# A change to a kernel

A Trainium2 kernel in Tile for eight cores. Each change is traced through the code before it is run; then its result is given, and at the end why.

## The reference

~~~python
import jax, jax.numpy as jnp
from jax import lax
import numpy as np
D_MODEL = 1024
BATCH = 1
SEQ = 128
DEPTH = 1
DEC_BATCH = 1
DEC_SEQ = 1024
PAST_LEN = 128
GRID_W = 64
CHUNK = 128
D_G = 1024
G_HEADS = 8
G_DIM = D_G // G_HEADS
D_RNN = 1024
LRU_HEADS = 16
LRU_DIM = D_RNN // LRU_HEADS
CONV_W = 4
CONV_PAD_L = 2
LRU_C = 8.0
D_FF = 4 * D_MODEL
N_MOD = 6
EPS = 1e-6
SPLITS = [D_G, 2 * D_G, 2 * D_G + D_RNN, 2 * D_G + 2 * D_RNN, 2 * D_G + 2 * D_RNN + D_MODEL]
IN_COLS = 2 * D_G + 2 * D_RNN + 2 * D_MODEL
kernel_name = "hybrid_gmlp_rglru_diffusion_step"
def _rmsnorm(x, g):
    xf = x.astype(jnp.float32)
    y = xf * lax.rsqrt(jnp.mean(xf * xf, axis=-1, keepdims=True) + EPS)
    return (y * g.astype(jnp.float32)).astype(x.dtype)
def _centred_dwconv(x, w, b):
    L = x.shape[1]
    xp = jnp.pad(x, ((0, 0), (CONV_PAD_L, CONV_W - 1 - CONV_PAD_L), (0, 0)))
    y = xp[:, 0:L] * w[0]
    for k in range(1, CONV_W):
        y = y + xp[:, k:k + L] * w[k]
    return y + b
def _lru_combine(e1, e2):
    a1, b1 = e1
    a2, b2 = e2
    return a1 * a2, a2 * b1 + b2
def _scan_dir(a, bx, h0, reverse):
    a_cum, h_zero = lax.associative_scan(_lru_combine, (a, bx), axis=1, reverse=reverse)
    return h_zero + a_cum * h0[:, None, :]
def _sgu(u, v, g_sgu, w_sp, b_sp):
    B, L, _ = v.shape
    vn = _rmsnorm(v, g_sgu).reshape(B, L // CHUNK, CHUNK, G_HEADS, G_DIM)
    s = jnp.einsum('gqp,bnpgc->bnqgc', w_sp, vn) + b_sp.T[None, None, :, :, None]
    return u * s.reshape(B, L, D_G)
def _rglru(xr, h0_f, h0_b, conv_w, conv_b, w_ra, b_ra, w_ri, b_ri, lam):
    B, L, _ = xr.shape
    xc = _centred_dwconv(xr, conv_w, conv_b)
    xh = xc.reshape(B, L, LRU_HEADS, LRU_DIM)
    r = jax.nn.sigmoid((jnp.einsum('blhi,dhij->bldhj', xh, w_ra).reshape(B, L, 2, D_RNN) + b_ra).astype(jnp.float32))
    ig = jax.nn.sigmoid((jnp.einsum('blhi,dhij->bldhj', xh, w_ri).reshape(B, L, 2, D_RNN) + b_ri).astype(jnp.float32))
    log_a = -LRU_C * r * jax.nn.softplus(-lam.astype(jnp.float32))
    a = jnp.exp(log_a)
    bx = jnp.sqrt(jnp.maximum(-jnp.expm1(2.0 * log_a), 1e-12)) * ig * xc.astype(jnp.float32)[:, :, None, :]
    h_f = _scan_dir(a[:, :, 0], bx[:, :, 0], h0_f, False)
    h_b = _scan_dir(a[:, :, 1], bx[:, :, 1], h0_b, True)
    return h_f + h_b, h_f[:, -1], h_b[:, 0]
def _layer(x, c_vec, h0_f, h0_b, p):
    mod = (jax.nn.silu(c_vec) @ p['w_ada'] + p['b_ada'])[:, None, :]
    sh1, sc1, g1, sh2, sc2, g2 = jnp.split(mod, N_MOD, axis=-1)
    h = _rmsnorm(x, p['g_pre_mix']) * (1.0 + sc1) + sh1
    z = h @ p['w_in']
    u, v, xr, gr, ga, gb = jnp.split(z, SPLITS, axis=-1)
    y_g = _sgu(jax.nn.gelu(u), jax.nn.gelu(v), p['g_sgu'], p['w_sp'], p['b_sp'])
    h_rnn, hf, hb = _rglru(xr, h0_f, h0_b, p['conv_w'], p['conv_b'], p['w_ra'], p['b_ra'],
                           p['w_ri'], p['b_ri'], p['lam'])
    y_r = h_rnn.astype(x.dtype) * jax.nn.gelu(gr)
    merged = jax.nn.sigmoid(ga) * (y_g @ p['w_br_g']) + jax.nn.sigmoid(gb) * (y_r @ p['w_br_r'])
    x = x + g1 * _rmsnorm(merged @ p['w_out'], p['g_post_mix'])
    h = _rmsnorm(x, p['g_pre_mlp']) * (1.0 + sc2) + sh2
    f = jnp.square(jax.nn.relu(h @ p['w_ff1'])) @ p['w_ff2']
    x = x + g2 * _rmsnorm(f, p['g_post_mlp'])
    return x, hf, hb
def setup_float32(seed: int = 0) -> dict:
    key = jax.random.key(0)
    ks = jax.random.split(key, 32)
    nrm = lambda k, s, sc: jax.random.normal(k, s, jnp.float32) * sc
    p_lam = jax.random.uniform(ks[20], (DEPTH, 2, D_RNN), jnp.float32, 0.9, 0.999)
    return {
        'x_prompt': nrm(ks[0], (BATCH, SEQ, D_MODEL), 1.0),
        'x_sample': nrm(ks[1], (DEC_BATCH, DEC_SEQ, D_MODEL), 1.0),
        'state_lru': nrm(ks[2], (DEC_BATCH, DEPTH, 2, D_RNN), 0.5),
        'c': nrm(ks[3], (DEC_BATCH, D_MODEL), 1.0),
        'c_ctx': nrm(ks[4], (D_MODEL,), 1.0),
        'w_ada': nrm(ks[5], (DEPTH, D_MODEL, N_MOD * D_MODEL), 0.5 * D_MODEL ** -0.5),
        'b_ada': nrm(ks[6], (DEPTH, N_MOD * D_MODEL), 0.01),
        'g_pre_mix': 1.0 + nrm(ks[7], (DEPTH, D_MODEL), 0.05),
        'g_post_mix': 1.0 + nrm(ks[8], (DEPTH, D_MODEL), 0.05),
        'g_pre_mlp': 1.0 + nrm(ks[9], (DEPTH, D_MODEL), 0.05),
        'g_post_mlp': 1.0 + nrm(ks[10], (DEPTH, D_MODEL), 0.05),
        'w_in': nrm(ks[11], (DEPTH, D_MODEL, IN_COLS), D_MODEL ** -0.5),
        'g_sgu': 1.0 + nrm(ks[12], (DEPTH, D_G), 0.05),
        'w_sp': nrm(ks[13], (DEPTH, G_HEADS, CHUNK, CHUNK), CHUNK ** -0.5),
        'b_sp': 1.0 + nrm(ks[14], (DEPTH, G_HEADS, CHUNK), 0.05),
        'conv_w': nrm(ks[15], (DEPTH, CONV_W, D_RNN), CONV_W ** -0.5),
        'conv_b': nrm(ks[16], (DEPTH, D_RNN), 0.01),
        'w_ra': nrm(ks[17], (DEPTH, 2, LRU_HEADS, LRU_DIM, LRU_DIM), LRU_DIM ** -0.5),
        'b_ra': nrm(ks[18], (DEPTH, 2, D_RNN), 0.1),
        'w_ri': nrm(ks[19], (DEPTH, 2, LRU_HEADS, LRU_DIM, LRU_DIM), LRU_DIM ** -0.5),
        'b_ri': nrm(ks[21], (DEPTH, 2, D_RNN), 0.1),
        'lam': jnp.log(p_lam) - jnp.log1p(-p_lam),
        'w_br_g': nrm(ks[22], (DEPTH, D_G, D_MODEL), D_G ** -0.5),
        'w_br_r': nrm(ks[23], (DEPTH, D_RNN, D_MODEL), D_RNN ** -0.5),
        'w_out': nrm(ks[24], (DEPTH, D_MODEL, D_MODEL), D_MODEL ** -0.5),
        'w_ff1': nrm(ks[25], (DEPTH, D_MODEL, D_FF), D_MODEL ** -0.5),
        'w_ff2': nrm(ks[26], (DEPTH, D_FF, D_MODEL), D_FF ** -0.5),
    }
def reference_float32(x_prompt, x_sample, state_lru, c, c_ctx, w_ada, b_ada, g_pre_mix, g_post_mix,
              g_pre_mlp, g_post_mlp, w_in, g_sgu, w_sp, b_sp, conv_w, conv_b, w_ra, b_ra,
              w_ri, b_ri, lam, w_br_g, w_br_r, w_out, w_ff1, w_ff2):
    y_prompt = x_prompt
    y_sample = x_sample
    B_ctx = x_prompt.shape[0]
    zeros_h = jnp.zeros((B_ctx, D_RNN), jnp.float32)
    ctx_states = []
    for l in range(DEPTH):
        p = {
            'w_ada': w_ada[l], 'b_ada': b_ada[l], 'g_pre_mix': g_pre_mix[l], 'g_post_mix': g_post_mix[l],
            'g_pre_mlp': g_pre_mlp[l], 'g_post_mlp': g_post_mlp[l], 'w_in': w_in[l], 'g_sgu': g_sgu[l],
            'w_sp': w_sp[l], 'b_sp': b_sp[l], 'conv_w': conv_w[l], 'conv_b': conv_b[l],
            'w_ra': w_ra[l], 'b_ra': b_ra[l], 'w_ri': w_ri[l], 'b_ri': b_ri[l], 'lam': lam[l],
            'w_br_g': w_br_g[l], 'w_br_r': w_br_r[l], 'w_out': w_out[l],
            'w_ff1': w_ff1[l], 'w_ff2': w_ff2[l],
        }
        y_prompt, hf, hb = _layer(y_prompt, c_ctx[None, :], zeros_h, zeros_h, p)
        ctx_states.append(jnp.stack([hf, hb], axis=1).astype(x_prompt.dtype))
        h0 = state_lru[:, l].astype(jnp.float32)
        y_sample, _, _ = _layer(y_sample, c, h0[:, 0], h0[:, 1], p)
    new_state_lru = jnp.stack(ctx_states, axis=1)
    return (y_prompt, y_sample, new_state_lru)
_drawn_inputs = setup_float32
def setup_float32(seed=0):
    import zlib
    import numpy as np
    out = dict(_drawn_inputs(seed))
    spreads = {}
    factors = {'state_lru': 7.429,
     'g_post_mix': 4.33,
     'g_pre_mlp': 3.628,
     'g_post_mlp': 4.108,
     'g_sgu': 7.947,
     'b_sp': 8.0,
     'b_ra': 2.868}
    for name, (base, spread) in spreads.items():
        noise = np.random.default_rng([zlib.crc32(name.encode()), seed]).standard_normal(out[name].shape)
        drawn = base * np.exp(spread * noise) if base else spread * noise
        out[name] = __import__('jax').numpy.asarray(drawn.astype(out[name].dtype))
    for name, factor in factors.items():
        out[name] = (out[name] * factor).astype(out[name].dtype)
    return out
def setup_inputs():
    return {k: jnp.asarray(v).astype(jnp.bfloat16) for k, v in setup_float32(0).items()}
def reference(**inputs):
    out = reference_float32(**{k: v.astype(jnp.float32) for k, v in inputs.items()})
    return jax.tree.map(lambda v: v.astype(jnp.bfloat16), out)
~~~

## The kernel

This version passes the check below. Parts that the changes do not touch are left out, as marked.

~~~python
from contextlib import ExitStack
from concourse import mybir, bass
from concourse.libnrt import PhysicalAddress, get_dma_mask_from_physical, logical_to_physical_core_id
from concourse.masks import make_identity
BF = mybir.dt.bfloat16
F32 = mybir.dt.float32
AF = mybir.ActivationFunctionType
OP = mybir.AluOpType
ET = mybir.EngineType
AX = ("core_a", "core_b", "hbm")
EPS = 1e-6
def input_shard_spec():
    return {
        "x_prompt": (None, AX, None),
        "x_sample": (None, AX, None),
        "c": (None, AX),
        "c_ctx": (AX,),
        "w_ada": (None, AX, None),
        "state_lru": (None, None, None, AX),
        "g_sgu": (None, AX),
        "w_sp": (None, AX, None, None),
        "b_sp": (None, AX, None),
# ... lines 23 to 32 left out
def kernel(tc, ins, outs):
    nc = tc.nc
    P = 128
    NO = 144
    NH = (64, 80)
    HL = ((0, 64), (64, 144))
    FL = ((0, 96), (96, 144))
    SYNC = mybir.DependencyInfo(mybir.DependencyClass.Sync, mybir.DependencyReason.DATA)
    xp, xsamp = ins["x_prompt"][0], ins["x_sample"][0]
    out_p, out_s, out_st = outs[0][0], outs[1][0], outs[2][0, 0]
    with ExitStack() as es:
        cst = es.enter_context(tc.sbuf_pool(name="cst", bufs=1))
        big = es.enter_context(tc.sbuf_pool(name="big", bufs=1))
        ps = es.enter_context(tc.psum_pool(name="ps", bufs=1))
        def zbank(dt=F32, name="zb"):
            return ps.tile([P, 512 if dt == F32 else 1024], dt, name=name, tag="z", bufs=6)
        def sbank(shape, dt=F32, name="sbk"):
            return ps.tile(shape, dt, name=name, tag="s", bufs=2)
        xh = big.tile([P, 4, 8, 256], BF, name="xh", tag="xt")
        xhpr = cst.tile([P, 8, P], BF, name="xhpr")
        ss_all = cst.tile([P, 8, 9], F32, name="ss_all")
        ag_all = [cst.tile([P, 8, NO], BF, name=f"ag_all{j}") for j in range(2)]
        yg_all = cst.tile([P, 8, NO], BF, name="yg_all")
        yr_all = cst.tile([P, 8, NO], BF, name="yr_all")
        h2p = [cst.tile([P, 8, n], BF, name=f"h2p{i}") for i, n in enumerate(NH)]
        fr = [cst.tile([P, 8, hi - lo], BF, name=f"fr{i}") for i, (lo, hi) in enumerate(FL)]
        st_all = cst.tile([2, 8, P], BF, name="st_all")
        tok_all = cst.tile([P, 8, 1], F32, name="tok_all")
        wbr2 = [big.tile([P, 8, 1024], BF, name=f"wb{i}") for i in range(2)]
        wbg, wbr = wbr2
        mod1_all = wbr[:, :, 0:64].bitcast(F32)
        mod2_all = wbr[:, :, 64:192].bitcast(F32)
# ... lines 65 to 70 left out
        def allgather(dst, src, sem, pat="R p f -> S p R f"):
            inc = cc.remote_dma_broadcast_einops(dst[:], src[:], remote_sem=sem, repeat=pat)
            cc.wait_inc(sem, inc, acquire=[dst[:]])
        def alltoall(dst, src, sem, pat="R p S f -> S p R f"):
            inc = cc.remote_dma_broadcast_einops(dst[:], src[:], remote_sem=sem, rearrange=pat)
            cc.wait_inc(sem, inc, acquire=[dst[:]])
        def arms():
            for arm in tc.SwitchCoreId([ET.Pool], n=128):
                me = arm.logical % 8
                def target(r):
                    pd = logical_to_physical_core_id(arm.logical - me + r, arm.node_id_4 & 1, trn_type="TRN2")
                    pa = PhysicalAddress.from_phys(pd)
                    return dict(pid=pa.pnc, routing_id=pa.rid, dma_engine_mask=get_dma_mask_from_physical(arm.pa.phys, pd))
                yield me, target
        def to_partner(dst, src, sem, **kw):
            for me, target in arms():
                cc.remote_dma(dst[:], src, remote_sem=sem, **kw, **target(me ^ 1))
            cc.wait_inc(sem, 16, acquire=[dst[:]])
        chain = []
        def bigload(out, in_, depth=3, after=None):
            d = nc.sync.dma_start(out=out, in_=in_)
            if len(chain) >= depth:
                tc.add_manual_dep(d.ins, chain[-depth].ins.name, SYNC, reason="load depth")
            if after is not None:
                tc.add_manual_dep(d.ins, after.ins.name, SYNC, reason="leave the queues to the exchange")
            chain.append(d)
        U, V, XR, GR, GA, GB = range(6)
        rvb = cst.tile([56, P], BF, name="rvb")
        rv2 = cst.tile([12, P], BF, name="rv2")
        cvb = cst.tile([P, 1], BF, name="cvb")
        rv3 = cst.tile([24, P], BF, name="rv3", tag="rvb")
        cT = cst.tile([P, 2], BF, name="cT")
        wada = ins["w_ada"][0]
        ada1 = [big.tile([P, 1024], BF, name=f"ada1{m}", tag=f"w{6 + m}") for m in range(2)]
        xo_row = big.tile([P, 1024], BF, name="xo_row", tag="th2")
        xo_pr = big.tile([P, P], BF, name="xo_pr", tag="th3")
        epst = cst.tile([P, 1], F32, name="epst")
        nc.vector.memset(epst[:], EPS)
        warm = cst.tile([P, 1], F32, name="warm")
# ... lines 110 to 117 left out
        win = [big.tile([P, 8, P], BF, name=f"win{m}", tag=f"w{m}") for m in range(6)]
        def load_w(m, after=None):
            bigload(win[m][:], wsrc[:, :, bass.ds(pid * 128 + m * 1024, 128)], after=after)
# ... lines 121 to 126 left out
        ada2 = big.tile([P, 4096], BF, name="ada2", tag="ada2")
        def load_br(t, nm):
            src = ins[nm][0].rearrange("(k p) n -> p k n", p=P)
            for h in range(4):
                bigload(t[:, 2 * h:2 * h + 2], src[:, 2 * h:2 * h + 2])
# ... lines 132 to 148 left out
        ident = cst.tile([P, P], BF, name="ident")
        make_identity(nc, ident[:])
        ones = cst.tile([P, P], BF, name="ones")
        nc.vector.memset(ones[:], 1.0)
        mhalf = cst.tile([P, 16], F32, name="mhalf")
        nc.vector.memset(mhalf[:], -0.5)
        quart = cst.tile([P, 1], F32, name="quart")
        nc.vector.memset(quart[:], 0.25)
        wblk = cst.tile([P, 4, P], BF, name="wblk")
        nc.vector.memset(wblk[:], 0.0)
        rowt = cst.tile([P, 256], BF, name="rowt")
        nc.vector.memset(rowt[:], 0.0)
        xrb = big.tile([P, 1158], BF, name="xrb", tag="xrb")
# ... lines 162 to 164 left out
        blk = big.tile([P, P], F32, name="blk", tag="L3")
# ... lines 166 to 171 left out
        thc = cst.tile([P, 2], F32, name="thc")
        tch = cst.tile([P, 2], F32, name="tch")
        scT = cst.tile([P, 2], BF, name="scT")
        ssx = cst.tile([P, 2], F32, name="ssx")
        sxp = cst.tile([P, 2], F32, name="sxp")
        rsx = cst.tile([P, 2], F32, name="rsx")
        junk = big.tile([P, 1024], BF, name="junk", tag="L5")
        xhr = big.tile([P, 1024], BF, name="xhr", tag="L0")
        xhp = big.tile([P, P], BF, name="xhp", tag="L1")
# ... lines 181 to 192 left out
        v1 = cst.tile([P, 56], F32, name="v1")
        cs = cst.tile([P, 2], F32, name="cs")
        ncs = cst.tile([P, 2], F32, name="ncs")
        def modpart(w, n, dst):
            for t in range(n):
                nc.tensor.matmul(dst[:, 2 * t:2 * t + 2], lhsT=w(t), rhs=scT[:], start=True, stop=True, skip_group_check=True)
        def keep_warm(n):
            wps = zbank()
            for _ in range(n):
                nc.tensor.matmul(wps[:, 0:P], lhsT=ident[:], rhs=ones[:], start=True, stop=True)
        xhs = big.tile([P, 4, 256], BF, name="xhs", tag="L2")
        xhps = big.tile([P, P], BF, name="xhps", tag="gu")
        xo = big.tile([P, 8, NO], BF, name="xo")
        def rows_T(rows, dst, after, between={}):
            tps = []
            for j in range(4):
                tps.append(zbank(BF))
                for kk in range(2):
                    nc.tensor.transpose(tps[j][:, 128 * kk:128 * kk + 128], rows[:, 256 * j + 128 * kk:256 * j + 128 * kk + 128], ident[:])
                if j in between:
                    between[j]()
            for j in range(4):
                d = (nc.scalar.copy if j >= 2 else nc.vector.tensor_copy)(
                    dst(j), tps[j][:, 0:256].rearrange("p (k t) -> p k t", t=128))
                after(j, d)
        def prompt_T(pr):
            tpp = zbank(BF)[:, 0:P]
            nc.tensor.transpose(tpp, pr[:], ident[:])
            return tpp.rearrange("p (r k) -> p k r", k=8)
        pm1 = zbank()
        m1p = cst.tile([P, 32], F32, name="m1p", tag="mp")
        def early_mod(h):
            for t in range(8 * h, 8 * h + 8):
                nc.tensor.matmul(pm1[:, 2 * t:2 * t + 2], lhsT=ada1[h][:, 128 * (t - 8 * h):128 * (t - 8 * h) + 128], rhs=scT[:],
                                 start=True, stop=True, skip_group_check=True)
        def send_piece(j, d):
            if j == 0:
                nc.vector.tensor_copy(m1p[:], pm1[:, 0:32])
                allgather(mod1_all, m1p, sems[0])
            allgather(xh[:, j], xhs[:, j], sems[(1, 15, 17, 18)[j]])
            if j == 0:
                nc.vector.scalar_tensor_tensor(junk[:, 0:128], xo_pr[:], 1.0 / 1024, xo_pr[:], OP.mult, OP.mult, accum_out=sxp[:, 0:1])
# ... lines 235 to 252 left out
        v2 = cst.tile([P, 35], F32, name="v2")
        lamt = cst.tile([P, 2], F32, name="lamt")
        convw, convb = v2[:, 24:28], v2[:, 28:29]
        hS = big.tile([P, 8, 1152], BF, name="hS", tag="hS")
        A1 = cst.tile([P, 8, 2], F32, name="A1")
        m1 = cst.tile([P, 16, 2], F32, name="m1", tag="ms")
        def modsum(dst, src, o):
            nc.vector.tensor_reduce(dst.rearrange("p n c -> p (n c)"), src.rearrange("p r n -> p n r"), mybir.AxisListType.X, OP.add)
            nc.vector.tensor_tensor(dst, dst, v1[:, o:o + dst.shape[1]].unsqueeze(2).broadcast_to(list(dst.shape)), OP.add)
        modsum(m1[:], mod1_all, 0)
        nc.vector.scalar_tensor_tensor(A1[:], m1[:, 8:16], 1.0, v1[:, 48:56].unsqueeze(2).broadcast_to([P, 8, 2]), OP.add, OP.mult)
        def modulate(j):
            for kk in range(2):
                k = 2 * j + kk
                dst, src = hS[:, k, 0:1024].rearrange("p (r t) -> p r t", t=128), xh[:, j, :, 128 * kk:128 * kk + 128]
                if kk and j < 2:
                    nc.scalar.activation(dst, src, AF.Identity, scale=A1[:, k, 0:1], bias=m1[:, k, 0:1])
                else:
                    nc.vector.tensor_scalar(dst, src, A1[:, k, 0:1], m1[:, k, 0:1], OP.mult, OP.add)
        def modulate_prompt(k, eng):
            dst = hS[:, k, 1024:1152].rearrange("p (r t) -> p r t", t=16)
            src = xhpr[:, :, 16 * k:16 * k + 16]
            if eng is nc.scalar:
                nc.scalar.activation(dst, src, AF.Identity, scale=A1[:, k, 1:2], bias=m1[:, k, 1:2])
            else:
                eng.tensor_scalar(dst, src, A1[:, k, 1:2], m1[:, k, 1:2], OP.mult, OP.add)
        PIECES = ((0, 512), (512, 1024), (1024, 1152))
        def zpiece(m, lo, hi):
            zp = zbank()
            for k in range(8):
                nc.tensor.matmul(zp[:, 0:hi - lo], lhsT=win[m][:, k, :], rhs=hS[:, k, lo:hi], start=(k == 0), stop=(k == 7))
            return zp
        W = 1155
        xr_ps = {}
        def xr_mm(j):
            for i, (lo, hi) in enumerate(PIECES[0:2]):
                if j == 0:
                    xr_ps[i] = zbank()
                for k in (2 * j, 2 * j + 1):
                    nc.tensor.matmul(xr_ps[i][:, 0:hi - lo], lhsT=win[XR][:, k, :], rhs=hS[:, k, lo:hi], start=(k == 0), stop=(k == 7))
        def xr_ev(j):
            lo, hi = PIECES[j]
            off = 2 + lo if lo < 1024 else 1029
            (nc.scalar.copy if j == 1 else nc.vector.tensor_copy)(xrb[:, off:off + hi - lo], xr_ps[j][:, 0:hi - lo])
        gv = big.tile([P, 9, P], BF, name="gv", tag="gv")
        gsq = big.tile([P, 9, P], BF, name="gsq", tag="gsq")
        ssv = cst.tile([P, 9], F32, name="ssv")
        v_ps = {}
        def v_mm(c):
            c0 = c // 4 * 4
            if c == c0:
                v_ps[c0] = zbank()
            for k in range(8):
                nc.tensor.matmul(v_ps[c0][:, 128 * (c - c0):128 * (c - c0) + 128], lhsT=hS[:, k, 128 * c:128 * c + 128],
                                 rhs=win[V][:, k, :], start=(k == 0), stop=(k == 7))
        def v_ev(c0, c1):
            nc.scalar.activation(gv[:, c0:c1], v_ps[c0][:, 0:128 * (c1 - c0)].rearrange("p (c f) -> p c f", f=P), AF.Gelu_apprx_tanh)
        dg = cst.tile([P, 4, P], BF, name="dg")
        hb = cst.tile([P, 4], F32, name="hb")
        sp = cst.tile([P, 8], F32, name="sp")
        def small_consts():
            nc.vector.tensor_copy(v2[:, 24:28], tpv2[:, 0:4])
            nc.vector.tensor_copy(v2[:, 29:35], tpv2[:, 4:10])
            nc.vector.tensor_copy(lamt[:], tpv2[:, 10:12])
            lam = lamt[:]
            nc.vector.tensor_scalar(sp[:, 0:2], lam, -1.0, None, OP.mult)
            nc.vector.tensor_tensor(sp[:, 2:4], lam, sp[:, 0:2], OP.min)
            nc.vector.tensor_scalar(hb[:], v2[:, 29:33], 0.5, None, OP.mult)
        def softplus():
            nc.scalar.activation(sp[:, 4:6], sp[:, 2:4], AF.Exp)
            nc.scalar.activation(sp[:, 6:8], sp[:, 4:6], AF.Ln, bias=1.0)
            nc.scalar.activation(warm[:], epst[:], AF.Gelu_apprx_tanh)
        def decay_consts():
            nc.vector.tensor_copy(v2[:, 28:29], cvb[:])
            nc.vector.scalar_tensor_tensor(cs[:], sp[:, 0:2], 0.0, sp[:, 6:8], OP.max, OP.add)
            nc.vector.tensor_scalar(ncs[:], cs[:], -4.0, None, OP.mult)
            nc.vector.tensor_scalar(cs[:], cs[:], -8.0, None, OP.mult)
        xsq = big.tile([P, 8, NH[0]], BF, name="xsq", tag="L4")
        s1 = big.tile([P, NH[0]], F32, name="s1", tag="rl")
        wsp = cst.tile([P, P], BF, name="wsp", tag="wsp")
# ... lines 333 to 335 left out
        for j in range(4):
            modulate(j)
            xr_mm(j)
            if j == 0:
# ... lines 340 to 342 left out
                for k in range(4):
                    nc.gpsimd.tensor_scalar(dg[:, k], ident[:], convw[:, k:k + 1], None, OP.mult)
                nc.gpsimd.dma_start(out=wsp[:], in_=ins["w_sp"][0, 0])
                nc.gpsimd.dma_start(out=rowt[0:1, 0:128], in_=ins["b_sp"][0])
                nc.gpsimd.dma_start(out=rowt[0:1, 128:256], in_=ins["g_sgu"][:, :])
            if j == 1:
                softplus()
# ... lines 350 to 353 left out
        xc = big.tile([P, W], BF, name="xc", tag="xc")
        GP = ((0, 511), (511, 1023), (1023, W))
        def conv(j):
            lo, hi = GP[j]
            zp = zbank()
            for k in range(4):
                nc.tensor.matmul(zp[:, 0:hi - lo], lhsT=dg[:, k], rhs=xrb[:, lo + k:hi + k], start=(k == 0), stop=(k == 3))
            if j == 1:
                nc.scalar.activation(xc[:, lo:hi], zp[:, 0:hi - lo], AF.Identity, bias=convb)
            else:
                nc.vector.tensor_scalar(xc[:, lo:hi], zp[:, 0:hi - lo], convb, None, OP.add)
        th = [big.tile([P, W], F32, name=f"th{g}", tag=f"L{2 + g}") for g in range(2)]
        th += [big.tile([P, W], BF, name=f"th{g}", tag=f"th{g}") for g in (2, 3)]
        def gate(g, j):
            lo, hi = GP[j]
            gp = zbank()
            nc.tensor.matmul(gp[:, 0:hi - lo], lhsT=wblk[:, g, :], rhs=xc[:, lo:hi], start=True, stop=True)
            nc.scalar.activation(th[g][:, lo:hi], gp[:, 0:hi - lo], AF.Tanh, bias=hb[:, g:g + 1], scale=0.5)
        conv(0)
# ... lines 373 to 375 left out
        for k in range(8):
            modulate_prompt(k, nc.vector if k % 2 else nc.gpsimd)
        gate(0, 0)
        gate(1, 0)
# ... lines 380 to 389 left out
        v_ev(8, 9)
        nc.scalar.activation(xsq[:], xo[:, :, 0:NH[0]], AF.Square)
        v_mm(4)
        v_mm(5)
# ... lines 394 to 397 left out
        tpw = sbank([P, P], BF, "tpw")
        nc.tensor.transpose(tpw[:], wsp[:], ident[:])
        wspT = cst.tile([P, P], BF, name="wspT")
        nc.vector.tensor_copy(wspT[:], tpw[:])
        gps = sbank([P, P], name="gps")
        nc.tensor.matmul(gps[:], lhsT=ones[:], rhs=rowt[:, 128:256], start=True, stop=True)
        gbc = cst.tile([P, P], BF, name="gbc", tag="wsp")
        nc.vector.tensor_copy(gbc[:], gps[:])
# ... lines 406 to 408 left out
        v_ev(4, 8)
        s1_ps = sbank([P, NH[0]], name="s1_ps")
        for k in range(8):
            nc.tensor.matmul(s1_ps[:], lhsT=ones[:], rhs=xsq[:, k], start=(k == 0), stop=(k == 7))
        nc.vector.tensor_copy(s1[:], s1_ps[:])
        pm2 = sbank([P, 64], name="pm2")
        modpart(lambda t: ada2[:, 128 * t:128 * t + 128], 32, pm2)
        m2p = cst.tile([P, 64], F32, name="m2p", tag="mp")
# ... lines 417 to 419 left out
        vn = big.tile([P, 9, P], BF, name="vn", tag="vn")
        nc.gpsimd.tensor_tensor(vn[:], gv[:], gbc[:].unsqueeze(1).broadcast_to([P, 9, P]), OP.mult)
        nc.vector.tensor_copy(m2p[:], pm2[:])
        allgather(mod2_all, m2p, sems[3])
        for d in range(2):
            nc.vector.scalar_tensor_tensor(th[2 + d][:], th[2 + d][:], 1.0, xc[:], OP.add, OP.mult)
        av = [big.tile([P, W], F32, name=f"av{d}", tag=f"L{d}") for d in range(2)]
        ty = [big.tile([P, W], F32, name=f"ty{d}", tag=f"L{4 + d}") for d in range(2)]
        ag = [big.tile([P, 8, NO], BF, name=f"ag{j}", tag=f"ag{j}") for j in range(2)]
        yg = big.tile([P, 8, NO], BF, name="yg", tag="yg")
        yr = big.tile([P, 8, NO], BF, name="yr", tag="yr")
        gu = big.tile([P, 1152], BF, name="gu", tag="gu")
        def slots(t, lo, hi):
            return t[:, lo // 128:hi // 128, 0:128] if lo < 1024 else t[:, :, 128:144]
        def pview(ap, lo):
            return ap.rearrange("p (s t) -> p s t", t=128 if lo < 1024 else 16)
        for d in range(2):
            nc.scalar.activation(ty[d][:], th[d][:], AF.Exp, bias=cs[:, d:d + 1], scale=cs[:, d:d + 1])
        for d in range(2):
            nc.scalar.activation(av[d][:], th[d][:], AF.Exp, bias=ncs[:, d:d + 1], scale=ncs[:, d:d + 1])
        sq = big.tile([P, 2, W], BF, name="sq", tag="xt")
        ggr = big.tile([P, 1152], BF, name="ggr", tag="ggr")
        for d in range(2):
            nc.scalar.activation(sq[:, d], ty[d][:], AF.Sqrt, scale=-0.25, bias=quart[:])
        u_ps = []
        def raw_u(idx):
            lo, hi = PIECES[idx]
            zp = zpiece(U, lo, hi)
            u_ps.append((lo, hi, zp))
        raw_u(0)
        raw_u(1)
        raw_u(2)
        ga_ps = [zpiece(GA, lo, hi) for lo, hi in PIECES]
        rv = cst.tile([P, 9], F32, name="rv")
        nc.vector.tensor_reduce(rv[:], ss_all[:].rearrange("p r c -> p c r"), mybir.AxisListType.X, OP.add)
        nc.vector.tensor_scalar(rv[:], rv[:], 1.0 / 1024, EPS, OP.mult, OP.add)
        nc.gpsimd.tensor_tensor(rv[:], rv[:], mhalf[:, 0:9], OP.pow)
        tpv3 = sbank([P, 24], BF, "tpv3")
        nc.tensor.transpose(tpv3[:], rv3[:], ident[0:24, 0:24])
        nc.vector.tensor_scalar(v2[:, 0:8], tpv3[:, 0:8], 0.5, None, OP.mult)
        nc.vector.tensor_copy(v2[:, 8:24], tpv3[:, 8:24])
        nc.vector.tensor_scalar(v1[:, 32:40], v1[:, 32:40], 1.0, None, OP.add)
        for lo, hi, zp in u_ps:
            nc.vector.tensor_copy(gu[:, lo:hi], zp[:, 0:hi - lo])
        for c in range(9):
            nc.vector.tensor_scalar(vn[:, c], vn[:, c], rv[:, c:c + 1], None, OP.mult)
        M4 = big.tile([P, 4, 64], F32, name="M4", tag="ggr")
        M2 = cst.tile([P, 32, 2], F32, name="M2", tag="ms")
        nc.gpsimd.tensor_tensor(M4[:], mod2_all[:, 0:4], mod2_all[:, 4:8], OP.add)
        nc.gpsimd.tensor_tensor(M4[:, 0:2], M4[:, 0:2], M4[:, 2:4], OP.add)
        nc.gpsimd.tensor_tensor(M4[:, 0], M4[:, 0], M4[:, 1], OP.add)
        nc.gpsimd.tensor_tensor(M2[:], M4[:, 0].rearrange("p (n c) -> p n c", c=2), v1[:, 16:48].unsqueeze(2).broadcast_to([P, 32, 2]), OP.add)
        worder = (6, 7, XR, V, U, GA, GR, GB)
        wout = [big.tile([P, 1024], BF, name=f"wout{k}", tag=f"w{k}") for k in worder[:4]]
        srco = ins["w_out"][0].rearrange("(k p) n -> p k n", p=P)
        for k in range(4):
            bigload(wout[k][:], srco[:, k])
        ff1 = big.tile([P, 8, 2048], BF, name="ff1")
        src1 = ins["w_ff1"][0].rearrange("(k p) n -> p k n", p=P)
        bigload(ff1[:, 0], src1[:, 0])
        load_br(wbr, "w_br_r")
        coef = cst.tile([P, 3, 8, 2], F32, name="coef")
        def vecb(o):
            return v2[:, o:o + 8].unsqueeze(2).broadcast_to([P, 8, 2])
        for q, o, g in ((0, 0, 0), (1, 16, 8), (2, 24, 16)):
            nc.gpsimd.tensor_tensor(coef[:, q], M2[:, o:o + 8], vecb(g), OP.mult)
        def spatial(idx):
            lo, hi = PIECES[idx]
            c0, c1 = lo // 128, hi // 128
            n = c1 - c0
            zp = zbank()
            nc.tensor.matmul(zp[:, 0:128 * n], lhsT=ones[:], rhs=rowt[:, 0:128].unsqueeze(1).broadcast_to([P, n, P]), start=True, stop=False,
                             skip_group_check=True)
            for c in range(c0, c1):
                nc.tensor.matmul(zp[:, 128 * (c - c0):128 * (c - c0) + 128], lhsT=vn[:, c], rhs=wspT[:], start=False, stop=(c == c1 - 1),
                                 skip_group_check=True)
            return zp
        hv = [big.tile([P, W], BF, name=f"hv{d}", tag=f"L{2 + d}") for d in range(2)]
        def scan(d, part=None):
            a, b, h, h0 = av[d], ty[d], hv[d], v2[:, 33 + d:34 + d]
            if d == 0:
                nc.vector.tensor_tensor_scan(h[:, 0:1024], a[:, 0:1024], b[:, 0:1024], h0, OP.mult, OP.add)
                nc.vector.tensor_tensor_scan(h[:, 1027:W], a[:, 1027:W], b[:, 1027:W], 0.0, OP.mult, OP.add)
            elif part == 0:
                nc.vector.tensor_tensor_scan(h[:, 1023:511:-1], a[:, 1023:511:-1], b[:, 1023:511:-1], h0, OP.mult, OP.add)
                nc.vector.tensor_copy(hmid[:], h[:, 512:513])
            else:
                nc.vector.tensor_tensor_scan(h[:, 511::-1], a[:, 511::-1], b[:, 511::-1], hmid[:], OP.mult, OP.add)
                nc.vector.tensor_tensor_scan(h[:, W - 1:1026:-1], a[:, W - 1:1026:-1], b[:, W - 1:1026:-1], 0.0, OP.mult, OP.add)
        hmid = cst.tile([P, 1], F32, name="hmid")
        def drive(d):
            return nc.vector.scalar_tensor_tensor(ty[d][:], sq[:, d], 0.5e-6, th[2 + d][:], OP.max, OP.mult)
        drive(0)
        scan(0)
        nc.scalar.activation(gu[:], gu[:], AF.Gelu_apprx_tanh)
        for idx, (lo, hi) in enumerate(PIECES):
            nc.scalar.activation(slots(ag[0], lo, hi), pview(ga_ps[idx][:, 0:hi - lo], lo), AF.Tanh, scale=0.5)
        alltoall(ag_all[0], ag[0], sems[4])
        for lo, hi in PIECES:
            zp = zpiece(GR, lo, hi)
            nc.scalar.activation(ggr[:, lo:hi], zp[:, 0:hi - lo], AF.Gelu_apprx_tanh)
        sps = [spatial(idx) for idx in range(3)]
        drive1 = drive(1)
        scan(1, 0)
        for idx in range(3):
            lo, hi = PIECES[idx]
            nc.vector.tensor_tensor(slots(yg, lo, hi), pview(gu[:, lo:hi], lo), pview(sps[idx][:, 0:hi - lo], lo), OP.mult)
        alltoall(yg_all, yg, sems[5])
        scan(1, 1)
        for lo, hi in PIECES:
# ... lines 530 to 532 left out
        st2 = cst.tile([P, 2], BF, name="st2")
        nc.vector.tensor_tensor(hv[0][:, 0:1024], hv[0][:, 0:1024], hv[1][:, 0:1024], OP.add)
        nc.vector.tensor_tensor(slots(yr, 0, 1024), pview(hv[0][:, 0:1024], 0), pview(ggr[:, 0:1024], 0), OP.mult)
        nc.vector.tensor_copy(st2[:, 0:1], hv[0][:, W - 1:W])
        nc.vector.tensor_tensor(hv[0][:, 1027:W], hv[0][:, 1027:W], hv[1][:, 1027:W], OP.add)
        yr_op = nc.vector.tensor_tensor(slots(yr, 1024, 1152), pview(hv[0][:, 1027:W], 1024), pview(ggr[:, 1024:1152], 1024), OP.mult)
        nc.vector.tensor_copy(st2[:, 1:2], hv[1][:, 1027:1028])
        alltoall(yr_all, yr, sems[6])
        alltoall(ag_all[1], ag[1], sems[22])
        wout += [big.tile([P, 1024], BF, name=f"wout{k}", tag=f"w{k}") for k in worder[4:]]
        ff2 = [big.tile([P, 8, 1024], BF, name=f"ff2{h}", tag=("xt", "hS")[h]) for h in range(2)]
# ... lines 544 to 552 left out
        cx = [big.tile([P, 8, NO], dt, name=f"cx{q}", tag=tg) for q, (dt, tg) in
              enumerate(((BF, "L4"), (BF, "L5"), (BF, "ag0"), (BF, "xc")))]
        csrc = (coef[:, 0], M2[:, 8:16], coef[:, 1], coef[:, 2])
        for q in (0, 2, 1, 3):
            nc.gpsimd.tensor_copy(cx[q][:, :, 0:128], csrc[q][:, :, 0:1].broadcast_to([P, 8, 128]))
            nc.gpsimd.tensor_copy(cx[q][:, :, 128:144], csrc[q][:, :, 1:2].broadcast_to([P, 8, 16]))
        def full(dt, name, tag):
            return big.tile([P, 8, NO], dt, name=name, tag=tag)
        TB1, TB2 = full(BF, "tb1", "L0"), full(BF, "tb2", "L1")
        X1, TT = full(BF, "x1", "L2"), full(BF, "t", "L3")
        MGT, SQ = full(BF, "mg", "gu"), full(BF, "sq", "gv")
        H2 = [big.tile([P, 8, n], BF, name=f"h2{i}", tag=("vn", "gsq")[i]) for i, n in enumerate(NH)]
        def stage(lhs, rhs, nk, n, m0, m1):
            zp = zbank()
            for m in range(m0, m1):
                for k in range(nk):
                    nc.tensor.matmul(zp[:, (m - m0) * n:(m - m0 + 1) * n], lhsT=lhs(k, m), rhs=rhs(k), start=(k == 0), stop=(k == nk - 1))
            return zp[:, 0:(m1 - m0) * n].rearrange("p (m t) -> p m t", t=n)
        def cols(w):
            return lambda k, m: w[:, k, 128 * m:128 * m + 128]
        MG = (((0, 4), (4, 8)), ((0, 4), (4, 8)))
        def branch_mm(w, src, i, m0, m1):
            lo, hi = HL[i]
            return stage(cols(w), lambda k: src[:, k, lo:hi], 8, hi - lo, m0, m1)
        def branch_ev(t, j, i, m0, m1, zv):
            lo, hi = HL[i]
            nc.vector.scalar_tensor_tensor(t[:, m0:m1, lo:hi], ag_all[j][:, m0:m1, lo:hi], 1.0, zv, OP.add, OP.mult)
            if j:
                nc.vector.tensor_tensor(MGT[:, m0:m1, lo:hi], TB1[:, m0:m1, lo:hi], TB2[:, m0:m1, lo:hi], OP.add)
        def branch_g(i, m0, m1):
            branch_ev(TB1, 0, i, m0, m1, branch_mm(wbg, yg_all, i, m0, m1))
        def branch_r(i, m0, m1):
            branch_ev(TB2, 1, i, m0, m1, branch_mm(wbr, yr_all, i, m0, m1))
        def ssum(lo, hi):
            sps = sbank([P, hi - lo], name="ssps")
            for m in range(8):
                nc.tensor.matmul(sps[:], lhsT=ones[:], rhs=SQ[:, m, lo:hi], start=(m == 0), stop=(m == 7))
            return sps
        def row_sd(sps, tag):
            sd = cst.tile([P, sps.shape[1]], F32, name=f"sd{tag}", tag="sd")
            nc.scalar.activation(sd[:], sps[:], AF.Sqrt, scale=1.0 / 1024, bias=epst[:])
            return sd
        def row_r(sd, tag):
            n = sd.shape[1]
            r = cst.tile([P, n], BF, name=f"rst{tag}", tag="rst", bufs=2)
            with nc.allow_low_precision("row scale, as the activations it scales"):
                nc.vector.reciprocal(r[:], sd[:])
            return r[:].unsqueeze(1).broadcast_to([P, 8, n])
        def rstd(sps, tag):
            return row_r(row_sd(sps, tag), tag)
        zo = {}
        def out_mm(i, g, k0, k1):
            (lo, hi), (m0, m1) = HL[i], MG[i][g]
            n = hi - lo
            if k0 == 0:
                zo[i, g] = zbank()
            for m in range(m0, m1):
                for k in range(k0, k1):
                    nc.tensor.matmul(zo[i, g][:, (m - m0) * n:(m - m0 + 1) * n], lhsT=wout[k][:, 128 * m:128 * m + 128], rhs=MGT[:, k, lo:hi],
                                     start=(m == m0 and k == 0), stop=(k == 7), skip_group_check=True)
            if k1 == 8:
                zo[i, g] = zo[i, g][:, 0:(m1 - m0) * n].rearrange("p (m t) -> p m t", t=n)
                nc.scalar.activation(SQ[:, m0:m1, lo:hi], zo[i, g], AF.Square, scale=0.5)
        def outproj(i, g):
            out_mm(i, g, 0, 8)
        def out_ev(i, g):
            (lo, hi), (m0, m1) = HL[i], MG[i][g]
            nc.vector.tensor_tensor(TT[:, m0:m1, lo:hi], zo[i, g], cx[0][:, m0:m1, lo:hi], OP.mult)
        def worder_k(k):
            return k
        def mid1(i, sps):
            lo, hi = HL[i]
            r = rstd(sps, f"a{i}")
            nc.vector.tensor_tensor(TT[:, :, lo:hi], TT[:, :, lo:hi], r, OP.mult)
            nc.vector.tensor_tensor(X1[:, :, lo:hi], TT[:, :, lo:hi], xo[:, :, lo:hi], OP.add)
            nc.scalar.activation(SQ[:, :, lo:hi], X1[:, :, lo:hi], AF.Square)
            nc.vector.tensor_tensor(TT[:, :, lo:hi], X1[:, :, lo:hi], cx[2][:, :, lo:hi], OP.mult)
        def mid2(i, sps):
            lo, hi = HL[i]
            r = rstd(sps, f"b{i}")
            nc.vector.tensor_tensor(TT[:, :, lo:hi], TT[:, :, lo:hi], r, OP.mult)
            nc.vector.tensor_tensor(H2[i][:], TT[:, :, lo:hi], cx[1][:, :, lo:hi], OP.add)
            to_partner(h2p[i], H2[i][:], sems[7 + i])
        ft2 = big.tile([P, 2, 16, NO], BF, name="ft2", tag="ada2")
        fto, ftp = ft2[:, 0], ft2[:, 1]
        nrl = [0]
        def ff1_group(ft, src, i, m0, m1):
            lo, hi = HL[i]
            n = hi - lo
            zv = stage(cols(ff1), lambda k: src[:, k], 8, n, m0, m1)
            nrl[0] += 1
            rl = big.tile([P, m1 - m0, n], BF, name=f"rl{n}", tag=("rl", "xrb")[nrl[0] % 2])
            nc.scalar.activation(rl[:], zv, AF.Relu)
            nc.vector.tensor_tensor(ft[:, m0:m1, lo:hi], rl[:], rl[:], OP.mult)
        n0 = NH[0]
        branch_g(0, 0, 8)
        branch_r(0, 0, 8)
        branch_g(1, 0, 4)
        for g in range(2):
            outproj(0, g)
            out_ev(0, g)
        zg1 = branch_mm(wbg, yg_all, 1, 4, 8)
        sA1 = ssum(*HL[0])
        zr0 = branch_mm(wbr, yr_all, 1, 0, 4)
        XT, T2 = TB1[:, :, 0:n0], TB2[:, :, 0:n0]
        nc.vector.tensor_tensor(XT, TT[:, :, 0:n0], xo[:, :, 0:n0], OP.mult)
        sdA = row_sd(sA1, "a0")
        nc.scalar.activation(T2, TT[:, :, 0:n0], AF.Square)
        rA = row_r(sdA, "a0")
        rA1 = rA[:, 0]
        branch_ev(TB1, 0, 1, 4, 8, zg1)
        branch_ev(TB2, 1, 1, 0, 4, zr0)
        s23 = sbank([P, 2, n0], name="s23")
        for q, src in enumerate((XT, T2)):
            for m in range(8):
                nc.tensor.matmul(s23[:, q], lhsT=ones[:], rhs=src[:, m], start=(m == 0), stop=(m == 7))
        zr1 = branch_mm(wbr, yr_all, 1, 4, 8)
        qA = cst.tile([P, n0], F32, name="qA")
        nc.vector.tensor_tensor(qA[:], s23[:, 1], rA1, OP.mult)
        nc.vector.tensor_tensor(TT[:, :, 0:n0], TT[:, :, 0:n0], rA, OP.mult)
        nc.vector.scalar_tensor_tensor(qA[:], s23[:, 0], 2.0, qA[:], OP.mult, OP.add)
        nc.vector.tensor_tensor(X1[:, :, 0:n0], TT[:, :, 0:n0], xo[:, :, 0:n0], OP.add)
        nc.vector.tensor_tensor(qA[:], qA[:], rA1, OP.mult)
        nc.vector.tensor_tensor(qA[:], qA[:], s1[:], OP.add)
        sdB = row_sd(qA, "b0")
        nc.vector.tensor_tensor(TT[:, :, 0:n0], X1[:, :, 0:n0], cx[2][:, :, 0:n0], OP.mult)
        rB = row_r(sdB, "b0")
        branch_ev(TB2, 1, 1, 4, 8, zr1)
        out_mm(1, 0, 0, 4)
        out_mm(1, 1, 0, 4)
        out_mm(1, 0, 4, 8)
        out_mm(1, 1, 4, 8)
        nc.vector.tensor_tensor(TT[:, :, 0:n0], TT[:, :, 0:n0], rB, OP.mult)
        nc.vector.tensor_tensor(H2[0][:], TT[:, :, 0:n0], cx[1][:, :, 0:n0], OP.add)
        to_partner(h2p[0], H2[0][:], sems[7])
        out_ev(1, 0)
        out_ev(1, 1)
        tok = cst.tile([P, 1], F32, name="tok")
        nc.gpsimd.tensor_copy(tok[:], MGT[:, 7, 143:144])
        allgather(tok_all, tok, sems[12])
        ff1_group(fto, H2[0], 0, 0, 8)
        sB1 = ssum(*HL[1])
        mid1(1, sB1)
        ff1_group(fto, H2[0], 0, 8, 16)
        sB2 = ssum(*HL[1])
        mid2(1, sB2)
        for m0 in (0, 8):
            ff1_group(ftp, h2p[0], 0, m0, m0 + 8)
        for m0 in range(0, 16, 4):
            ff1_group(fto, H2[1], 1, m0, m0 + 4)
        x1row = big.tile([P, 2, 1024], BF, name="x1row", tag="L1")
        tp = zbank(BF)
        for k in range(8):
            nc.tensor.transpose(tp[0:96, 128 * k:128 * k + 128], X1[:, k, 0:96], ident[:])
        nc.scalar.copy(x1row[0:96, 0], tp[0:96, :])
        tp = zbank(BF)
        for k in range(8):
            o = 64 * (k // 4)
            nc.tensor.transpose(tp[o:o + 64, 128 * (k % 4):128 * (k % 4) + 128], X1[:, k, 80:144], ident[:])
        nc.scalar.copy(x1row[:, 1, 0:512], tp[:, 0:512])
        tps = sbank([2, P], BF, name="tps")
        nc.tensor.transpose(tps[:], st2[:], ident[:])
        strow = cst.tile([2, P], BF, name="strow")
        nc.vector.tensor_copy(strow[:], tps[:])
        allgather(st_all, strow, sems[11])
        for m0 in range(0, 16, 4):
            ff1_group(ftp, h2p[1], 1, m0, m0 + 4)
        nc.sync.dma_start(out=out_st.rearrange("s (r p) -> s r p", p=P), in_=st_all[:])
        yrow = [big.tile([96, 1024], BF, name="yrow0", tag="th2"), big.tile([128, 512], BF, name="yrow1", tag="th3")]
        for t in yrow:
            nc.gpsimd.tensor_copy(t[:, 0:8], tok_all[0:t.shape[0], :, 0])
        GB2 = full(BF, "gf", "gu")
        fs = [big.tile([P, 8, hi - lo], BF, name=f"fs{i}", tag=("yg", "vn")[i]) for i, (lo, hi) in enumerate(FL)]
        def ff2_mm(ft, j, m0, m1, between={}):
            lo, hi = FL[j]
            n = hi - lo
            zp = zbank()
            for m in range(m0, m1):
                if m in between:
                    between[m]()
                for k in range(16):
                    nc.tensor.matmul(zp[:, (m - m0) * n:(m - m0 + 1) * n], lhsT=ff2[k // 8][:, k % 8, 128 * m:128 * m + 128], rhs=ft[:, k, lo:hi],
                                     start=(m == m0 and k == 0), stop=(k == 15), skip_group_check=True)
            return zp[:, 0:(m1 - m0) * n].rearrange("p (m t) -> p m t", t=n)
        def partner_mm(j, m0, m1, sem):
            nc.scalar.copy(fs[j][:, m0:m1], ff2_mm(ftp, j, m0, m1))
            if sem is not None:
                s0 = 0
                to_partner(fr[j][:, s0:m1], fs[j][:, s0:m1], sem, **(dict(local_sem=sems[20]) if j else {}))
        own_z = {}
        def own_mm(j, m0, m1, between={}):
            own_z[j, m0] = ff2_mm(fto, j, m0, m1, between)
        def own_ev(j, m0, m1):
            lo, hi = FL[j]
            zv = own_z[j, m0]
            nc.tensor.matmul(zv, lhsT=ident[:], rhs=fr[j][:, m0:m1], start=False, stop=True, skip_group_check=True)
            nc.scalar.activation(SQ[:, m0:m1, lo:hi], zv, AF.Square)
            nc.vector.tensor_tensor(GB2[:, m0:m1, lo:hi], zv, cx[3][:, m0:m1, lo:hi], OP.mult)
        def own_pe(j, ps2, m0, m1):
            lo, hi = (FL[0], (80, 144))[j]
            n = hi - lo
            sps, tp = ps2
            for o in ((0,), (0, 64))[j]:
                for m in range(m0, m1):
                    nc.tensor.matmul(sps[o:o + n, :], lhsT=SQ[:, m, lo:hi], rhs=ones[:, 0:1], start=(m == 0), stop=(m == 7),
                                     skip_group_check=True)
            for k in range(m0, m1):
                o, c = (0, k) if j == 0 else (64 * (k // 4), k % 4)
                nc.tensor.transpose(tp[o:o + n, 128 * c:128 * c + 128], GB2[:, k, lo:hi], ident[:])
        def send_rows(parts, last=None):
            for me, target in arms():
                for dst, src, sem in parts:
                    if me:
                        cc.remote_dma(dst[:, me], src, remote_sem=sem, local_sem=sems[20], **target(0))
                    else:
                        inc = sum(target(r)["dma_engine_mask"].bit_count() for r in range(1, 8))
                        cc.wait_inc(sem, inc, acquire=[dst])
                if last is not None:
                    n = target(me ^ 1)["dma_engine_mask"].bit_count() + (target(0)["dma_engine_mask"].bit_count() * 4 if me else 0)
                    cc.wait_inc(sems[20], n, acquire_for_writing=last, block_collective=True)
        def own_rows(j, ps2):
            sps, tp = ps2
            np_ = (96, 128)[j]
            r = cst.tile([P, 1], F32, name=f"rr{j}")
            nc.scalar.activation(r[0:np_, :], sps[0:np_, :], AF.Sqrt, scale=1.0 / 1024, bias=epst[0:np_, :])
            nc.vector.reciprocal(r[0:np_, :], r[0:np_, :])
            for h in range((2, 1)[j]):
                c = slice(512 * h, 512 * h + 512)
                nc.vector.scalar_tensor_tensor(yrow[j][:, c], tp[0:np_, c], r[0:np_, :], x1row[0:np_, j, c], OP.mult, OP.add)
        def give_rows(j):
            if j == 0:
                send_rows([(rows_in[0][h], yrow[0][:, 512 * h:512 * h + 512], sems[(13, 16)[h]]) for h in range(2)])
            else:
                send_rows([(rows_in[1][o], yrow[1][64 * o + 16:64 * o + 64], sems[(14, 19)[o]]) for o in range(2)],
                          [fs[1][:], yrow[0][:], yrow[1][:]])
        rows_in = [[wbr2[0][0:96, :, 512 * h:512 * h + 512] for h in range(2)],
                   [wbr2[1][64 * h + 16:64 * h + 64, :, 512 * h:512 * h + 512] for h in range(2)]]
        OS = out_s.rearrange("(r t) d -> t r d", t=128)
        OPR = out_p.rearrange("(r t) d -> t r d", t=16)
# ... lines 792 to 797 left out
        own_ev(0, 4, 8)
        t0 = t0[0], zbank(BF)
        partner_mm(1, 0, 4, None)
        own_pe(0, t0, 0, 8)
        own_rows(0, t0)
        give_rows(0)
        partner_mm(1, 4, 8, sems[10])
        t1 = sbank([P, 1], name="ssr1"), zbank(BF)
        own_mm(1, 0, 4)
        own_mm(1, 4, 8, {6: lambda: own_ev(1, 0, 4)})
# ... lines 808 to 825 left out
~~~

## The check

Each version is built for the chip and then run in the instruction-level simulator with its race detector on. The run must end, and the outputs must be finite and agree with the reference within bounds. A version can fail by a data race, a semaphore race, a deadlock, NaN or inf, wrong values, a read of memory that it has not written, or a refusal by the build. The simulator fills memory that was never written with NaN and refuses most reads of bytes that still belong to an earlier tile. Tile gives a tile its slot at its first write; tiles of one tag take their slots in the order in which the code first writes them, while other ready work may be reordered; a deadlock over slots is found when the kernel is built.

## Change 1, to the kernel above

~~~diff
--- before.py
+++ after.py
@@ -438,7 +438,6 @@
         for d in range(2):
             nc.scalar.activation(av[d][:], th[d][:], AF.Exp, bias=ncs[:, d:d + 1], scale=ncs[:, d:d + 1])
         sq = big.tile([P, 2, W], BF, name="sq", tag="xt")
-        ggr = big.tile([P, 1152], BF, name="ggr", tag="ggr")
         for d in range(2):
             nc.scalar.activation(sq[:, d], ty[d][:], AF.Sqrt, scale=-0.25, bias=quart[:])
         u_ps = []
@@ -456,19 +455,10 @@
         nc.gpsimd.tensor_tensor(rv[:], rv[:], mhalf[:, 0:9], OP.pow)
         tpv3 = sbank([P, 24], BF, "tpv3")
         nc.tensor.transpose(tpv3[:], rv3[:], ident[0:24, 0:24])
-        nc.vector.tensor_scalar(v2[:, 0:8], tpv3[:, 0:8], 0.5, None, OP.mult)
-        nc.vector.tensor_copy(v2[:, 8:24], tpv3[:, 8:24])
-        nc.vector.tensor_scalar(v1[:, 32:40], v1[:, 32:40], 1.0, None, OP.add)
         for lo, hi, zp in u_ps:
             nc.vector.tensor_copy(gu[:, lo:hi], zp[:, 0:hi - lo])
         for c in range(9):
             nc.vector.tensor_scalar(vn[:, c], vn[:, c], rv[:, c:c + 1], None, OP.mult)
-        M4 = big.tile([P, 4, 64], F32, name="M4", tag="ggr")
-        M2 = cst.tile([P, 32, 2], F32, name="M2", tag="ms")
-        nc.gpsimd.tensor_tensor(M4[:], mod2_all[:, 0:4], mod2_all[:, 4:8], OP.add)
-        nc.gpsimd.tensor_tensor(M4[:, 0:2], M4[:, 0:2], M4[:, 2:4], OP.add)
-        nc.gpsimd.tensor_tensor(M4[:, 0], M4[:, 0], M4[:, 1], OP.add)
-        nc.gpsimd.tensor_tensor(M2[:], M4[:, 0].rearrange("p (n c) -> p n c", c=2), v1[:, 16:48].unsqueeze(2).broadcast_to([P, 32, 2]), OP.add)
         worder = (6, 7, XR, V, U, GA, GR, GB)
         wout = [big.tile([P, 1024], BF, name=f"wout{k}", tag=f"w{k}") for k in worder[:4]]
         srco = ins["w_out"][0].rearrange("(k p) n -> p k n", p=P)
@@ -478,11 +468,6 @@
         src1 = ins["w_ff1"][0].rearrange("(k p) n -> p k n", p=P)
         bigload(ff1[:, 0], src1[:, 0])
         load_br(wbr, "w_br_r")
-        coef = cst.tile([P, 3, 8, 2], F32, name="coef")
-        def vecb(o):
-            return v2[:, o:o + 8].unsqueeze(2).broadcast_to([P, 8, 2])
-        for q, o, g in ((0, 0, 0), (1, 16, 8), (2, 24, 16)):
-            nc.gpsimd.tensor_tensor(coef[:, q], M2[:, o:o + 8], vecb(g), OP.mult)
         def spatial(idx):
             lo, hi = PIECES[idx]
             c0, c1 = lo // 128, hi // 128
@@ -510,6 +495,21 @@
         def drive(d):
             return nc.vector.scalar_tensor_tensor(ty[d][:], sq[:, d], 0.5e-6, th[2 + d][:], OP.max, OP.mult)
         drive(0)
+        nc.vector.tensor_scalar(v2[:, 0:8], tpv3[:, 0:8], 0.5, None, OP.mult)
+        nc.vector.tensor_copy(v2[:, 8:24], tpv3[:, 8:24])
+        nc.vector.tensor_scalar(v1[:, 32:40], v1[:, 32:40], 1.0, None, OP.add)
+        M4 = big.tile([P, 4, 64], F32, name="M4", tag="ggr")
+        M2 = cst.tile([P, 32, 2], F32, name="M2", tag="ms")
+        nc.gpsimd.tensor_tensor(M4[:], mod2_all[:, 0:4], mod2_all[:, 4:8], OP.add)
+        nc.gpsimd.tensor_tensor(M4[:, 0:2], M4[:, 0:2], M4[:, 2:4], OP.add)
+        nc.gpsimd.tensor_tensor(M4[:, 0], M4[:, 0], M4[:, 1], OP.add)
+        nc.gpsimd.tensor_tensor(M2[:], M4[:, 0].rearrange("p (n c) -> p n c", c=2), v1[:, 16:48].unsqueeze(2).broadcast_to([P, 32, 2]), OP.add)
+        coef = cst.tile([P, 3, 8, 2], F32, name="coef")
+        def vecb(o):
+            return v2[:, o:o + 8].unsqueeze(2).broadcast_to([P, 8, 2])
+        for q, o, g in ((0, 0, 0), (1, 16, 8), (2, 24, 16)):
+            nc.gpsimd.tensor_tensor(coef[:, q], M2[:, o:o + 8], vecb(g), OP.mult)
+        ggr = big.tile([P, 1152], BF, name="ggr", tag="ggr")
         scan(0)
         nc.scalar.activation(gu[:], gu[:], AF.Gelu_apprx_tanh)
         for idx, (lo, hi) in enumerate(PIECES):
@@ -645,23 +645,28 @@
             nc.scalar.activation(rl[:], zv, AF.Relu)
             nc.vector.tensor_tensor(ft[:, m0:m1, lo:hi], rl[:], rl[:], OP.mult)
         n0 = NH[0]
+        n0 = NH[0]
         branch_g(0, 0, 8)
+        branch_g(1, 0, 4)
         branch_r(0, 0, 8)
-        branch_g(1, 0, 4)
+        branch_g(1, 4, 8)
         for g in range(2):
             outproj(0, g)
             out_ev(0, g)
-        zg1 = branch_mm(wbg, yg_all, 1, 4, 8)
-        sA1 = ssum(*HL[0])
-        zr0 = branch_mm(wbr, yr_all, 1, 0, 4)
+        zr0 = zbank()
+        for m in range(4):
+            for k in range(8):
+                nc.tensor.matmul(zr0[:, m * NH[1]:(m + 1) * NH[1]], lhsT=wbr[:, k, 128 * m:128 * m + 128], rhs=yr_all[:, k, n0:NO],
+                                 start=(k == 0), stop=(k == 7))
+            if m == 1:
+                sA1 = ssum(*HL[0])
         XT, T2 = TB1[:, :, 0:n0], TB2[:, :, 0:n0]
         nc.vector.tensor_tensor(XT, TT[:, :, 0:n0], xo[:, :, 0:n0], OP.mult)
         sdA = row_sd(sA1, "a0")
         nc.scalar.activation(T2, TT[:, :, 0:n0], AF.Square)
         rA = row_r(sdA, "a0")
         rA1 = rA[:, 0]
-        branch_ev(TB1, 0, 1, 4, 8, zg1)
-        branch_ev(TB2, 1, 1, 0, 4, zr0)
+        branch_ev(TB2, 1, 1, 0, 4, zr0[:, 0:4 * NH[1]].rearrange("p (m t) -> p m t", t=NH[1]))
         s23 = sbank([P, 2, n0], name="s23")
         for q, src in enumerate((XT, T2)):
             for m in range(8):
~~~

### Trace

1. The diff, hunk by hunk, as facts.
 - Hunk 1 removes the `ggr = big.tile(...)` line from its place before the Sqrt activations (pool big, tag `ggr`).
 - Hunk 2 removes the three vector ops on `v2[:, 0:24]` and `v1[:, 32:40]`, and the tiles `M4` (tag `ggr`) and `M2` (tag `ms`) with their four Pool adds, which read `mod2_all`.
 - Hunk 3 removes `coef`, `vecb` and the three Pool multiplies.
 - Hunk 4 puts all of these back after `drive(0)`, followed by the `ggr` tile call.
 - Hunk 5 repeats `n0 = NH[0]`, reorders the branch calls, replaces `zg1` with `branch_g(1, 4, 8)`, and writes out the `zr0` matmuls with `ssum(*HL[0])` after m = 1. It touches PSUM tags `z` (6) and `s` (2), and TB1, TB2, MGT.

2. Tag `ggr`, one slot. M4's first write is still the Pool add of `mod2_all[:, 0:4]` and `mod2_all[:, 4:8]`. ggr's first write is still the Gelu after `zpiece(GR, lo, hi)`, which comes later. M4's last read is the add into M2, and that needs nothing from ggr. The order M4, then ggr, is unchanged, so moving the tile() call is harmless and no slot cycle arises here.

3. Tag `ms`: `m1`, then `M2`. m1's readers are A1 and the modulate calls, all far above either place. M2's first write moves down past `drive(0)`. Its readers, the coef multiplies and `csrc`, stay below it. This closes.

4. tpv3 in tag `s`. Its two vector reads move below `drive(0)`. Is another sbank tile requested in between? `spatial` uses `zbank()`, and the next sbank in the printed text is in `ssum`, much lower. `scan(0)` reads column 33 of v2, written by `nc.vector.tensor_copy(v2[:, 29:35], tpv2[:, 4:10])` in `small_consts`, not by the moved copies. `v1[:, 32:40]` gets its +1 before the M2 add in the new text as well. The coef multiplies read `v2[:, 0:24]` after both copies. This closes.

5. What bytes does M4 read, and who wrote them last? At the top stands `mod2_all = wbr[:, :, 64:192].bitcast(F32)`, with `wbg, wbr = wbr2`. So mod2_all has no storage of its own: for each of the 8 rows it is bf16 columns 64 to 191 of wbr, 256 bytes per row, 64 fp32 values.
 - Writer one: `allgather(mod2_all, m2p, sems[3])`, which ends with `cc.wait_inc(sem, inc, acquire=[dst[:]])`.
 - Writer two: `load_br(wbr, "w_br_r")`, which loops h = 0 to 3 with `bigload(t[:, 2 * h:2 * h + 2], ...)`. h = 0 fills rows 0 and 1 across all 1024 columns, h = 1 rows 2 and 3, and h = 3 rows 6 and 7. Every row of mod2_all is overwritten.
 - Before the change, the order of the text is allgather, M4 reads, load_br. The loads come after the reads as write-after-read dependencies.
 - After it, load_br keeps its place above `spatial`, while the M4 adds stand below `drive(0)`. The order is allgather, load_br, M4 reads.

6. Can the tracked dependencies restore the old order? Dependencies follow the order in which accesses are traced. The M4 adds are now reads after the four wbr loads, so they wait for those DMAs and receive w_br_r. The scheduler may move ready work about, but may not lift a read above a write it depends on. The stale-alias question therefore ends in a failure on every schedule: `M4[:]` is the sum of rows 0 to 3 and 4 to 7 of weight bits read as fp32.

7. Is it a race instead? The acquire over `mod2_all` makes the arrival an access of those wbr bytes, and the load is traced after it, so the load waits for the gather. The M4 reads wait on the load's completion; the Trainium skill's DMA page says that once the full semaphore increment has arrived the data has landed. Every pair is ordered, only in the wrong order. It is also not a read of another tile's bytes, since wbr is one tile and the bytes are written.

8. Are the values finite? Each fp32 is a pair of neighbouring bf16 weights, and the upper half is the odd column's weight. `w_br_r` is drawn with scale 1024 ** -0.5, about 0.031, so the fp32 is about that odd weight. The sum over 8 rows is about 0.03 × 2.8 = 0.09, and the M2 add then adds the b_ada part from v1. No NaN or inf pattern appears. The true g1, sh2, sc2 and g2 come from silu(c) @ w_ada with scale 0.5 / 32, and have magnitudes of a few tenths.

9. Where does it reach? `coef[:, 0]` is M2[0:8] times the halved post-mix gain and feeds `cx[0]`, so g1 is wrong in x1. coef 1 and coef 2 use M2[16:24] and M2[24:32], and `csrc[1]` is M2[8:16], so sc2, g2 and sh2 are wrong too. The post-norm gains are about 4.3 and 4.1, so the residual terms change by order one against an x of about 1. Both y_prompt and y_sample go wrong. No divisor is poisoned: qA is assembled from squares and the matching cross term of the same TT, so it equals a sum of squares up to rounding, and `row_sd` adds EPS.

10. The branch hunk. `branch_g(0, 0, 8)` fills 8 × 64 = 512 columns, one bank. `branch_g(1, 0, 4)` and `branch_g(1, 4, 8)` use 4 × 80 = 320 columns each and write TB1[:, 0:4, 64:144] and TB1[:, 4:8, 64:144]. `branch_ev(TB2, 1, 1, 0, 4, ...)` later reads the first, and the call with zr1 the second; both are already written. XT takes TB1 columns 0 to 63, after their MGT adds in `branch_r(0, 0, 8)`. This closes.

11. The hand-written zr0. For m = 0 the columns are 0 to 79, and for m = 3 they are 240 to 319, with start at k = 0 and stop at k = 7, as in `stage`. Each m finishes before the next begins, so a cleared written-bit of an earlier m is never accumulated on again. The ssum after m = 1 goes to an `s` bank, a different one, and its SQ input was written by the two outproj calls above. The rearranged view is 320 columns as 4 by 80. This closes.

12. Forecast: the build should succeed and the run should end, since slot orders and waits stay acyclic. The certain fault is from steps 5 and 6: the second modulation is read out of wbr after w_br_r has replaced it. The outputs should be finite and far from the reference. A race over wbr ranks well below, because the acquire and the tile's tracking order every access.

Verdict before the run: it gives wrong values (chance of passing: 3 in 100).

### Result

The version gave wrong values.

~~~text
AssertionError: relative error 9.056731e-01 > 2e-2
assert 0.9056730520444862 < 0.02
~~~

## Trying a fix

Step 5 found this fault, and step 6 settled the order. The relative error 9.056731e-01 against 2e-2 fits a second modulation summed from w_br_r. The read `M4[:]` of `mod2_all` has to precede `load_br(wbr, "w_br_r")`; moving the load keeps the block below `drive(0)`.

~~~diff
--- before.py
+++ after.py
@@ -468,5 +468,4 @@
         src1 = ins["w_ff1"][0].rearrange("(k p) n -> p k n", p=P)
         bigload(ff1[:, 0], src1[:, 0])
-        load_br(wbr, "w_br_r")
         def spatial(idx):
             lo, hi = PIECES[idx]
@@ -502,4 +501,5 @@
         M2 = cst.tile([P, 32, 2], F32, name="M2", tag="ms")
         nc.gpsimd.tensor_tensor(M4[:], mod2_all[:, 0:4], mod2_all[:, 4:8], OP.add)
+        load_br(wbr, "w_br_r")
         nc.gpsimd.tensor_tensor(M4[:, 0:2], M4[:, 0:2], M4[:, 2:4], OP.add)
         nc.gpsimd.tensor_tensor(M4[:, 0], M4[:, 0], M4[:, 1], OP.add)
~~~

The first M4 add is the only reader of `mod2_all`, so all four wbr loads again wait for it. No printed bigload stands between the old and new places, so `chain` keeps its order and depth. No tile or semaphore is added. The add waits for the gather and its slot, and neither needs the moved loads, so a cycle is unlikely. The remaining risk is a fault in the rewritten branch hunk that the wrong modulation hid; steps 10 and 11 make that unlikely. Chance of passing: 90 in 100.

The patched version passed the check.

The pass confirms that reading `mod2_all` before `load_br(wbr, "w_br_r")` removes the wrong values; the patched version was not run on a chip. The patch cures the fault and keeps the block below `drive(0)`. It gives up the load's earlier place in the text. Moving only the first `M4` add, with the `M4` tile() call that it needs, back above the load would also restore the order; that was not run. The branch hunk passed with the rest and was not tested alone.

## Why change 1 failed

The deciding rule is Tile's: a dependency follows the order in which accesses are traced, and an access through a view such as `mod2_all` counts as an access of the bytes of its parent `wbr` that it covers. Before the change, the `M4` add stood above the load, so the load had to wait as a write after that read. A chip would compute the same wrong values, since the program itself orders the read after the loads; it was not run there.

The trace in hindsight. The forecast was right. Step 5 decided it by finding that `mod2_all` shares the bytes of `wbr` and that `load_br` overwrites all eight rows before the moved read; step 6 showed that no schedule restores the old order. Both hold.

Recounted: columns 64 to 191 are 128 bf16, 256 bytes, 64 fp32; 8 × 64 = 512 and 4 × 80 = 320 columns; 0.031 × √8 ≈ 0.09.

The failing result agrees with step 7, wrong values and no race, and with step 8, finite values. Step 8's size for the true modulation is an estimate. The patched version passed with the branch hunk of steps 10 and 11 in place, and no second fault showed.

To carry over. When reads are moved later in a Tile kernel, look up whether the tile read is a view of another tile's bytes, and check that no write to those bytes, through the parent or another view, lies between the old place and the new one.
